# A change to a kernel

A Trainium2 kernel in raw Bass. Each change is traced through the code before it is run; then its result is given, and at the end why.

## The inputs

From the reference program:

~~~python
D_MODEL = 2048
BATCH = 1
SEQ = 256
DEPTH = 2
CHUNK = 64
N_LEFT_CHUNKS = 8
BAND = (N_LEFT_CHUNKS + 1) * CHUNK
A_HEADS = 16
A_HEAD_DIM = 64
A_WIDTH = A_HEADS * A_HEAD_DIM
MAX_REL = 128
N_REL = 2 * MAX_REL + 1
S5_WIDTH = D_MODEL // 2
S5_GROUP = 16
S5_GROUPS = S5_WIDTH // S5_GROUP
S5_STATE = 64
DT_MIN = 0.001
DT_MAX = 0.1
C_HEADS = 16
C_HEAD_DIM = 128
C_WIDTH = C_HEADS * C_HEAD_DIM
Q_BLOCK = 128
EVEN_MIX = A_WIDTH + S5_WIDTH
W_IN_EVEN = 3 * A_WIDTH + S5_WIDTH + A_WIDTH + S5_WIDTH
W_IN_ODD = 3 * C_WIDTH + C_WIDTH + C_HEADS
N_EVEN = (DEPTH + 1) // 2
N_ODD = DEPTH // 2
EPS = 1e-6
N_EVEN_2 = (DEPTH + 1) // 2
N_ODD_2 = DEPTH // 2
NORM_EPS = 1e-6
NEG_INF = -1e30
FORCE_SCORE = 1e30
TINY = 1e-30
D_A = D_MODEL
A_DK = 128
A_HEADS_2 = D_A // 128
A_DV = D_A // A_HEADS_2
A_QK = A_HEADS_2 * A_DK
A_CHUNK = 64
D_B = D_MODEL
B_HEADS = 16
B_DH = D_B // B_HEADS
B_KV = 4
B_HPG = B_HEADS // B_KV
B_KVW = B_KV * B_DH
CMP_LEN = 32
CMP_STRIDE = 16
SEL_LEN = 64
def setup_inputs(seed=0):
    out = dict(first_inputs(seed))
    for name, value in second_inputs(seed + 1).items():
        if name != "x":
            out[name + "_2"] = value
    return out
def setup_inputs(seed=0):
    import zlib
    import numpy as np
    out = dict(_drawn_inputs(seed))
    spreads = {}
    factors = {'norm_even_g': 3.808,
     's5_lambda_re': 64.0,
     's5_lambda_im': 33.88,
     's5_log_dt': 34.128,
     's5_b_re': 47.48,
     's5_b_im': 48.336,
     's5_c_re': 47.368,
     's5_c_im': 48.808,
     'w_glu': 3.265,
     'b_glu': 33.26,
     'norm_odd_g': 8.0}
    for name, (base, spread) in spreads.items():
        noise = np.random.default_rng([zlib.crc32(name.encode()), seed]).standard_normal(out[name].shape)
        drawn = base * np.exp(spread * noise) if base else spread * noise
        out[name] = __import__('jax').numpy.asarray(drawn.astype(out[name].dtype))
    for name, factor in factors.items():
        out[name] = (out[name] * factor).astype(out[name].dtype)
    return out
~~~

## The kernel

This version passes the check below. Parts that the changes do not touch are left out, as marked.

~~~python
from contextlib import ExitStack
import math
import numpy as np
import concourse.bass as bass
from concourse import mybir
F32 = mybir.dt.float32
U32 = mybir.dt.uint32
ALU = mybir.AluOpType
ACT = mybir.ActivationFunctionType
AX_X = mybir.AxisListType.X
P = 128
T = 256
D = 2048
KT = D // P
HALF = P
RING = 7
SLOTS = 10
TILES = 16
SLOT = TILES * P
# ... lines 20 to 22 left out
HEADS = 16
# ... lines 24 to 26 left out
NCMP = 15
CMP_LEN, CMP_STRIDE = 32, 16
RGB = 10
CHUNK = 64
# ... lines 31 to 34 left out
LEVEL_ORDER = (LEVELS,) + tuple(range(LEVELS))
# ... lines 36 to 50 left out
ds = bass.ds
# ... lines 52 to 67 left out
class Steps:
# ... lines 69 to 71 left out
    def mark(self, instruction):
        instruction.then_inc(self.sem, 1)
        self.n += 1
        return instruction
    def settle(self):
        self.eng.wait_ge(self.sem, self.base + self.i * self.per + self.n)
    def enter(self, i, per):
        self.base, self.n, self.i, self.per = self.base + self.n, 0, i, per
    def leave(self, times):
        assert self.n == self.per, f"{self.sem}: {self.n} steps per turn, not {self.per}"
        self.base, self.n, self.i, self.per = self.base + times * self.per, 0, 0, 0
class Load:
    def __init__(self, slot, src, width, freed, others=0):
        self.slot, self.src, self.width, self.freed, self.others = slot, src, width, freed, others
class Phase:
    def __init__(self, turns, units, loads, scratch=()):
        self.turns, self.units, self.loads, self.scratch = turns, units, loads, scratch
class Fast:
    def __init__(self, ph, pairs, kh, first, one_set=False):
        self.ph, self.pairs, self.kh, self.first, self.one_set = ph, pairs, kh, first, one_set
# ... lines 92 to 95 left out
def plan(phases):
    units = 0
    landed = [0] * SLOTS
    last = [0] * SLOTS
# ... lines 100 to 114 left out
        ph.scratch_free = {s: last[s] for s in ph.scratch}
# ... lines 116 to 123 left out
def program(nc, a, out):
    with ExitStack() as ctx:
        def sb(name, shape, dt=F32):
            return ctx.enter_context(nc.sbuf_tensor(name, shape, dt))
        def signal(name):
            s = ctx.enter_context(nc.semaphore(name))
            signals.append(s)
            return s
        signals = []
        psum = ctx.enter_context(nc.psum_tensor("psum", [P, 8, 512], F32))
        bank = [psum[:, n, :] for n in range(8)]
# ... lines 135 to 137 left out
        mix = sb("mix", [P, 32, T])
# ... lines 139 to 146 left out
        ident, ones = ccol("ident"), ccol("ones")
# ... lines 148 to 164 left out
        gate = sb("gate", [P, T])
        gz = sb("gz", [P, T])
        wide_a = sb("wide_a", [P, 8, T])
        wide_b = sb("wide_b", [P, 8, T])
# ... lines 169 to 176 left out
        w6 = sb("w6", [P, 2, 2, T])
        small = sb("small", [P, 256])
        cur = sb("cur", [P, 32])
# ... lines 180 to 193 left out
        hgrn = Phase(HEADS, 9, [Load((0, 1, 2, 4)[n], tiles("w_hgrn", n), SLOT, 6 + n) for n in range(4)], (3,))
# ... lines 195 to 203 left out
        first, rest = four("w_out4", (0, 1, 2, 3)), [Load(8 + n, tiles("w_out4b", n), 8 * P, 7 * n + 7)
                                                     for n in range(2)]
# ... lines 206 to 209 left out
        fast_h = Fast(hgrn, ((0, 1, None),), 8, 48, True)
# ... lines 211 to 228 left out
        fast_h.spare, fast_h.spare_slots = [wides[2][:, 0:HALF_SLOT], wides[2][:, HALF_SLOT:SLOT], lower(3)], (3, 3, 3)
# ... lines 230 to 232 left out
        def weights(f, q, part, j):
            n0, n1, more = f.pairs[q]
# ... lines 235 to 239 left out
        def pieces(f, q):
            n0, n1, more = f.pairs[q]
            lo, hi = (f.ph.loads[n].slot for n in (n0, n1))
            out = [([lower(lo), at(lo, HALF_SLOT, SLOT), lower(hi), at(hi, HALF_SLOT, SLOT)],
                    [s[:, 0:HALF_SLOT] for s in f.spare])]
            if more is not None:
                e, w = f.ph.loads[more].slot, (f.kh - 8) * P
                out.append(([at(e, n * w, (n + 1) * w) for n in range(4)],
                            [s[:, 0:w] for s in f.spare_rest]))
            return out
# ... lines 250 to 256 left out
        sums_h = [sums_in(mix_flat[:, 16 * T:32 * T], 8)[:, f] for f in range(4)]
# ... lines 258 to 265 left out
        q_two, k_two, v_two, z_two, gate_two = w2, w5, w8, w6[:, 0, :, :], w6[:, 1, :, :]
        keys_two, values_two, queries, zs = w5, w8, (w6[:, 0, :, :], w6[:, 1, :, :]), (w9, w2)
        near_low, near_high, head_gate = qT[:, 0:P], kT, (gate, vN)
        wide_b_flat = wide_b[:, :, :].rearrange("p k t -> p (k t)")
# ... lines 270 to 272 left out
        raw, raw_last = mix[:, 16:32, :], mix[:, 0:16, :]
        fq, far_part = prob[:, :, 0:T], w6[:, 1, 1, 0:P]
        z_rg, z_gate = prob[:, :, 0:T], w6[:, 1, :, :]
        landed = [ctx.enter_context(nc.semaphore(f"landed{s}")) for s in range(SLOTS)]
        used = ctx.enter_context(nc.semaphore("used"))
# ... lines 278 to 282 left out
        def done(ph, i, unit):
            return ph.base + i * ph.units + unit
        def wait_load(pe, ph, i, n):
            ld = ph.loads[n]
            pe.wait_ge(landed[ld.slot], ld.land0 + i * ld.land_per)
        def tile(ph, n, t):
            return at(ph.loads[n].slot, t * P, (t + 1) * P)
# ... lines 290 to 301 left out
        sums_made, forms_made = signal("sums_made"), signal("forms_made")
# ... lines 303 to 327 left out
        hf_in, hf_exp, hf_split, hf_ln, hb_ready = (signal(n) for n in (
            "hf_in", "hf_exp", "hf_split", "hf_ln", "hb_ready"))
        hq_tanh, hq_used, hv_ready, hg_tanh, hg_used = (signal(n) for n in (
            "hq_tanh", "hq_used", "hv_ready", "hg_tanh", "hg_used"))
# ... lines 332 to 337 stand in the diff
        gate_exp = signal("gate_exp")
        ckv_ready, cblk_ready, c_tanh, c_silu, c_out, c_kept = (signal(n) for n in (
            "ckv_ready", "cblk_ready", "c_tanh", "c_silu", "c_out", "c_kept"))
# ... lines 341 to 354 left out
        fl = wide_a[0:16, 0:4, :]
# ... lines 356 to 374 left out
        def after(n):
            return n + CREDIT
        def spans(eng, lv):
            m = 1 << lv
            bv = w5[:, 1, :].rearrange("p (n c m) -> p n c m", c=2, m=m)
            dv = wide_a[:, lv, :].rearrange("p (n c m) -> p n c m", c=2, m=m)
            ref = bv[:, :, 0, m - 1:m].to_broadcast([P, P // m, m])
            yield eng.tensor_tensor(dv[:, :, 0, :], ref, bv[:, :, 0, :], ALU.subtract)
            yield eng.tensor_tensor(dv[:, :, 1, :], bv[:, :, 1, :], ref, ALU.subtract)
        @block.sync
        def _(sp):
            def fill(ph, ld, i, first):
                if ld.src is None:
# ... lines 388 to 390 left out
                    sp.dma_start(ring[:, ld.slot, 0:512], a["s5_bc"][ds(i, 1)].rearrange("a p n -> (a p) n"))\
                        .then_inc(landed[ld.slot], 16)
                    for e in range(2):
                        rows = a["rel"][ds(2 * i + e, 1)].rearrange("a p n -> (a p) n")
                        sp.dma_start(ring[:, ld.slot, 512 + e * T:768 + e * T], rows)\
                            .then_inc(landed[ld.slot], 16)
# ... lines 397 to 403 left out
                sp.dma_start(at(ld.slot, 0, ld.width), ld.src(i)).then_inc(landed[ld.slot], 16)
# ... lines 405 to 410 left out
            fill(even1, even1.loads[0], 0, True)
            sp.dma_start(con[:, square_mats:], a["consts"][:, square_mats:]).then_inc(con_in, 16)
            for ph in phases:
                for ld in sorted(ph.loads[1 if ph is even1 else 0:], key=lambda ld: ph is not out4 or ld.slot < RING):
                    fill(ph, ld, 0, True)
                if ph.turns > 1:
                    with sp.Fori(1, ph.turns) as i:
                        for ld in ph.loads:
# ... lines 419 to 424 left out
        def _(pe):
            def product(ph, i, n, dst, k0=0, k1=KT, h_from=None):
                if k0 == 0:
                    wait_load(pe, ph, i, n)
                for k in range(k0, k1):
                    if h_from is not None:
                        pe.wait_ge(h_ready, after(h_from + k + 1))
                    mm = pe.matmul(dst[:, 0:T], tile(ph, n, k), h[:, k, :], start=k == 0, stop=k == KT - 1)
                if k1 == KT:
                    mm.then_inc(used, 1)
            def values(ph, i, n, dst):
                wait_load(pe, ph, i, n)
                for tt in range(2):
                    for k in range(KT):
                        mm = pe.matmul(dst[:, tt * P:(tt + 1) * P], h[:, k, tt * P:(tt + 1) * P], tile(ph, n, k),
# ... lines 440 to 443 left out
                pe.matmul(bank[7][:, 0:T], ones, ssq[:, :], start=True, stop=True).then_inc(sum_ready, 1)
            def norm_pair(out_n):
                pe.wait_ge(ssq_ready, after(out_n + 1))
# ... lines 447 to 457 stand in the diff
                for k in range(KT):
                    if k % 4 == 0:
                        pe.wait_ge(squares, after(k // 4 + 1))
                    mm = pe.matmul(bank[7][:, 0:T], ones, mix[:, k, :], start=k == 0, stop=k == KT - 1)
                mm.then_inc(sum_ready, 1)
            def block_products(f, i, q, act, sums, sums_needed, late=None, banks_free=(), hooks=(), begun=0,
# ... lines 464 to 466 left out
                first, second, third = (bank[f.bank(q) + n][:, 0:P] for n in range(3))
                early, later = slice(0, P), slice(P, T)
                def run(unit, dst, weight, tokens, new, k0=0, k1=kh):
                    for j in range(k0, k1):
                        stationary, moving = (tokens(j), weight(j)) if tokens_out else (weight(j), tokens(j))
                        mm = pe.matmul(dst, stationary, moving, start=new and j == 0,
# ... lines 473 to 484 left out
                if f.pairs[q][2] is not None:
                    wait_load(pe, ph, i, f.pairs[q][2])
                pe.wait_ge(first_read, after(2 * g))
                upto = kh if late is None else late[0]
# ... lines 489 to 491 left out
                pe.wait_ge(forms_made, after(2 * g + 1))
                pe.wait_ge(sums_made, after(sums_needed - 2 if late is None else late[3]))
                pe.wait_ge(later_read, after(5 * g - 1))
                run(2, second, form(0), lambda j: sums[1][:, j], True, 0, upto)
                pe.wait_ge(later_read, after(5 * g))
                third_upto = kh if late is None else max(upto - 4, 1)
                run(3, third, form(1), lambda j: sums[0][:, j], True, 0, third_upto)
                if late is not None:
                    next_load, _, next_rest = f.pairs[1]
                    wait_load(pe, ph, i, next_load)
                    if next_rest is not None:
# ... lines 503 to 509 left out
                    run(2, second, form(0), lambda j: sums[1][:, j], True, upto)
                    run(3, third, form(1), lambda j: sums[0][:, j], True, third_upto)
                pe.wait_ge(sums_made, after(sums_needed - 1))
                pe.wait_ge(later_read, after(5 * g + 1))
                run(4, second, block(2), lambda j: sums[2][:, j], False)
                pe.wait_ge(first_read, after(2 * g + 1))
                run(5, first, block(1), lambda j: act(1, j, early), False)
                pe.wait_ge(forms_made, after(2 * g + 2))
                pe.wait_ge(later_read, after(5 * g + 2))
                run(6, second, form(2), lambda j: act(1, j, later), False)
                pe.wait_ge(sums_made, after(sums_needed))
                pe.wait_ge(later_read, after(5 * g + 3))
                run(7, third, block(3), lambda j: sums[3][:, j], False)
# ... lines 523 to 643 left out
            unscaled(lambda k: at(7, k * HEADS, (k + 1) * HEADS), bank[6][0:HEADS, 0:T], raw, KT, lambda: norm(0))
# ... lines 645 to 683 left out
            with pe.Fori(1, TWO_HEADS) as i:
# ... lines 685 to 687 left out
            def levels(j, positions):
                for pos in positions:
                    lv = LEVEL_ORDER[pos]
                    if pos == 0:
                        pe.wait_ge(w_low, after(j + 1))
                    if pos == 5:
                        pe.wait_ge(w_high, after(8 * j + 8))
                    pe.wait_ge(lv_used, after(8 * j + max(pos - 2, 0)))
                    dst = bank[LEVEL_BANKS[pos % 3]][:, 0:T]
                    for b in range(2):
                        cols = slice(b * P, (b + 1) * P)
                        if lv < LEVELS:
                            mm = pe.matmul(dst[:, cols], wide_b[:, lv, cols], wide_b[:, lv, cols],
                                           start=True, stop=True)
                        else:
# ... lines 703 to 709 stand in the diff
                pe.wait_ge(lv_used, after(8 * j + 8))
                pe.wait_ge(att_ready, after(j + 1))
                pe.wait_ge(hv_ready, after(j + 1))
                pe.matmul(bank[5][:, 0:P], small[:, 0:P], vN[:, 0:P], start=True, stop=True)
# ... lines 714 to 728 stand in the diff
                                       stop=k == KT - 1)
                    mm.then_inc(used, 6)
                    pe.wait_ge(h_ready, after(3 * KT))
                else:
                    j = i - 1
# ... lines 734 to 750 stand in the diff
            product(cmp_in, 0, 0, bank[0], 0, 4)
            levels(last, (0, 1, 2))
            product(cmp_in, 0, 0, bank[0], 4, 8)
# ... lines 754 to 759 stand in the diff
            product(cmp_in, 0, 1, bank[1], 0, 4)
            attend(last)
            product(cmp_in, 0, 1, bank[1], 4, KT)
            turn_output(last)
            with pe.Fori(1, GROUPS) as i:
                for n in range(2):
                    pe.wait_ge(ckv_ready, after(2 * i + n - 1))
                    product(cmp_in, i, n, bank[n])
            wait_load(pe, gates, 0, 0)
            for tt in range(2):
                for k in range(KT):
                    mm = pe.matmul(bank[6][:, tt * P:(tt + 1) * P], h[:, k, tt * P:(tt + 1) * P],
                                   at(3, k * 48, k * 48 + P), start=k == 0, stop=k == KT - 1)
            mm.then_inc(used, 1)
            for n in range(2):
                pe.wait_ge(cblk_ready, after(n + 1))
                blk = (wide_a, wide_c)[n].rearrange("p k t -> p (k t)")
# ... lines 777 to 784 left out
            def compress_out():
                wait_load(pe, cmp_w1, 0, 4)
                pe.wait_ge(h_mixed, after(HEADS))
# ... lines 788 to 801 left out
            def scores(i, e):
# ... lines 803 to 807 left out
                for tt in range(2):
                    mm = pe.matmul(bank[3 + tt][:, 384:384 + NCMP], query[:, tt * P:(tt + 1) * P], kc_cur[:, 0:NCMP],
                                   start=True, stop=True)
                mm.then_inc(s_ready, 1)
            def turn(i, e):
# ... lines 813 to 815 left out
                for tt in range(2):
                    mm = pe.transpose(bank[5 + tt][0:NCMP, 384:512], prob_c[:, tt, :], ident)
# ... lines 818 to 884 left out
        def _(s):
# ... lines 886 to 892 left out
            def norm_pair():
                st.mark(s.activation(unused[:, :], ccol("ones", 0, 1), ACT.Abs_reciprocal_sqrt))
                st.settle()
                s.wait_ge(pair_mean, after(1))
                s.activation(rstd[:, :], nv, ACT.Abs_reciprocal_sqrt).then_inc(rms_guess, 1)
                s.wait_ge(final_mean, after(1))
                s.activation(sq[:, 0, :], ssq[:, :], ACT.Abs_reciprocal_sqrt).then_inc(final_guess, 1)
            def keep_raw(block, g, dst):
                s.activation(dst, block, ACT.Copy, scale=g).then_inc(raw_ready, 1)
            def first_reads(f, i, q, dst, added=None, between=None):
                n_pair = f.number(i, q)
                s.wait_ge(used, done(f.ph, i, 7 * q + 1))
# ... lines 905 to 908 left out
                s.wait_ge(used, done(f.ph, i, 7 * q + 5))
# ... lines 910 to 912 left out
            def block_reads(f, turns, first, x_before, tail=None, g=None, x_raw=None, scaled=None,
                            between=None):
# ... lines 915 to 963 left out
            s.activation(s5t[:, 0, :], pcol("log_dt"), ACT.Exp).then_inc(s5_act, 1)
            s.wait_ge(sp_in, after(1))
            st.mark(s.activation(rgt[:, 1, :], rgt[:, 0, :], ACT.Exp, scale=-1.0))
            s.activation(lbt[:, 1, :], lbt[:, 0, :], ACT.Exp).then_inc(sp_exp, 1)
            s.wait_ge(s5_mid, after(1))
            s.activation(s5[:, 0, 0:32], s5t[:, 1, :], ACT.Exp).then_inc(s5_act, 1)
# ... lines 970 to 972 left out
            for c in range(4):
                s.wait_ge(x_in[c], 16)
                s.activation(mix[:, 4 * c:4 * c + 4, :], x[:, 4 * c:4 * c + 4, :], ACT.Square).then_inc(squares, 1)
# ... lines 976 to 979 left out
            with s.Fori(0, PAIRS) as i:
                s.wait_ge(used, done(even1, i, 1))
# ... lines 982 to 984 left out
                s.wait_ge(used, done(even1, i, 2))
# ... lines 986 to 993 left out
                s.wait_ge(used, done(even1, i, 3))
                s.activation(kT[:, :], bank[0][:, 0:T], ACT.Copy).then_inc(k_ready, 1)
                s.wait_ge(used, done(even1, i, 4))
# ... lines 997 to 1001 left out
                s.wait_ge(used, done(even1, i, 5))
                s.activation(gate[:, :], bank[0][:, 0:T], ACT.Tanh, scale=0.5).then_inc(za_tanh, 1)
# ... lines 1004 to 1006 left out
                s.wait_ge(used, done(even1, i, 6))
# ... lines 1008 to 1010 left out
            for b in range(8):
                s.wait_ge(used, done(glu, 0, b + 1))
# ... lines 1013 to 1018 left out
            st.mark(s.activation(fl[:, 2, :], fl[:, 1, :], ACT.Exp, scale=-1.0))
            st.settle()
            s.activation(fl[:, 3, :], fl[:, 2, :], ACT.Ln, bias=ccol("ones", 0, 1)[0:16, :]).then_inc(f_ln, 1)
            def two_heads(i, first):
# ... lines 1023 to 1031 left out
                s.wait_ge(used, done(odd1, i, 22))
# ... lines 1033 to 1037 left out
                s.wait_ge(used, done(odd1, i, 26))
# ... lines 1039 to 1043 left out
            with s.Fori(1, TWO_HEADS) as i:
                two_heads(i, False)
            s.wait_ge(g_made, after(1))
            block_reads(fast2, 4, 0, 8, 1, g_both, raw_last, pcol("g_final"))
            norm_pair()
            def gate_of(j):
                s.wait_ge(used, done(hgrn, j, 9))
                s.wait_ge(hq_used, after(j + 1))
                s.activation(gate[:, :], bank[1][:, 0:T], ACT.Tanh, scale=0.5).then_inc(hg_tanh, 1)
            def keep_far(j):
                s.wait_ge(att_far, after(j + 1))
                s.activation(far_part, bank[4][:, 0:P], ACT.Copy).then_inc(att_ready, 1)
            def squares_of(j):
                s.wait_ge(ho_ready, after(j + 1))
                for tt in range(2):
                    st.mark(s.activation(w6[:, 1, 0, tt * P:(tt + 1) * P], bank[5][:, tt * P:(tt + 1) * P], ACT.Square,
                                         accum_out=stat[:, 0, tt, 0:1]))
# ... lines 1061 to 1063 left out
            def guess_of():
                st.settle()
                s.activation(stat[:, 2, :, 0], stat[:, 1, :, 0], ACT.Exp, scale=-0.5).then_inc(ho_guess, 1)
            def head(i, first):
                st.enter(0 if first else i - 1, 1 if first else 4)
                f_pair = fast_h.number(i, 0)
                if not first:
                    first_reads(fast_h, i, 0, fq, None, lambda: keep_far(i - 1))
                    squares_of(i - 1)
                s.wait_ge(hf_in, after(i + 1))
                s.activation(w2[:, 1, :], w2[:, 0, :], ACT.Exp, scale=-1.0).then_inc(hf_exp, 1)
                s.wait_ge(later_read, after(5 * f_pair + 5))
                s.wait_ge(hg_used, after(i))
                s.activation(gate[:, :], fq[:, 1, :], ACT.Tanh, scale=0.5).then_inc(hq_tanh, 1)
                if not first:
                    log_of()
                s.wait_ge(hf_split, after(i + 1))
                st.mark(s.activation(w8[:, 0, :], w4[:, 0, :], ACT.Ln))
                s.activation(w8[:, 1, :], w4[:, 1, :], ACT.Ln, scale=1.0 / SPLIT).then_inc(hf_ln, 1)
                if not first:
# ... lines 1084 to 1094 stand in the diff
                head(i, False)
            keep_far(HEADS - 1)
            squares_of(HEADS - 1)
            log_of()
            guess_of()
            with s.Fori(0, GROUPS) as i:
                for n in range(2):
                    s.wait_ge(used, done(cmp_in, i, n + 1))
                    s.activation(wide_b[:, ds(i + 4 * n, 1), :].rearrange("p a t -> p (a t)"), bank[n][:, 0:T],
                                 ACT.Copy).then_inc(ckv_ready, 1)
            s.wait_ge(used, done(gates, 0, 1))
            s.activation(w2[:, 0, 0:96].rearrange("p (a n) -> p a n", a=2),
                         bank[6][:, 0:T].rearrange("p (a n) -> p a n", a=2)[:, :, 0:48], ACT.Exp, scale=-1.0)\
                .then_inc(gate_exp, 1)
            for n in range(2):
                s.wait_ge(used, done(cmp_w1, 0, 2 * n + 2))
# ... lines 1111 to 1113 left out
            def keep_turned(i, e):
                s.wait_ge(pt_ready, after(s_base + 4 * i + e + 1))
                for tt in range(2):
                    s.activation(probT_c[0:NCMP, tt * P:(tt + 1) * P], bank[5 + tt][0:NCMP, 384:512], ACT.Copy)
                for b in range(2):
                    s.activation(probT[:, b, :], bank[5 + b][:, 0:384], ACT.Copy).then_inc(pt_used, 1)
            def head_exps(i, e):
                s.wait_ge(m_ready, after(s_base + 4 * i + e + 1))
                for tt in range(2):
                    s.activation(prob_c[:, tt, :], score_c[:, tt, :], ACT.Exp, bias=stat[:, 1, tt, 0:1], scale=P ** -0.5,
                                 accum_out=stat[:, 2, tt, 0:1])
# ... lines 1125 to 1156 left out
            with s.Fori(1, GROUPS) as i:
                group(i, False)
            block_reads(fast3, 4, 0, 16, between=lambda: keep_turned(GROUPS - 1, 3))
            block_reads(fast3, 4, 4, 16, 2, pcol("g_odd2"), raw_last)
            norm(3)
            def root(i):
                s.wait_ge(rg_v, after(i + 1))
                s.activation(w6[:, 0, :, :], w3[:, :, :], ACT.Sqrt, scale=0.25).then_inc(rg_s, 1)
            def rg_block(i, first):
# ... lines 1166 to 1169 left out
                if not first:
                    first_reads(fast_rg, i, 0, xpad[:, :, 4:T + 4], None, lambda: root(i - 1))
                    s.wait_ge(used, done(rg, i, 8))
# ... lines 1173 to 1181 left out
                s.activation(w5[:, :, :], w5[:, :, :], ACT.Exp, scale=-1.0).then_inc(rg_log, 1)
                s.wait_ge(rg_mixed, after(i))
                if not first:
                    s.wait_ge(used, done(rg, i, 12))
# ... lines 1186 to 1204 left out
        def _(g):
# ... lines 1206 to 1209 left out
            with g.Fori(0, PAIRS) as i:
                for t in range(4):
                    g.wait_ge(rot_used, after(4 * i + t + 1))
                    g.wait_ge(y_ready, after(4 * i + 2 * (t // 2)))
                    g.tensor_tensor(w6[:, t % 2, 0, :], w8[:, 0, :], w9[:, 1, :], ALU.add).then_inc(state_ready, 1)
                    g.tensor_tensor(w6[:, t % 2, 1, :], w9[:, 0, :], w8[:, 1, :], ALU.subtract).then_inc(state_ready, 1)
# ... lines 1216 to 1230 left out
            with g.Fori(0, TWO_HEADS - 1) as i:
                masks(i)
                g.wait_ge(ck_ready, after(4 * i + 4))
                g.dma_start(cum_two, rows[ds(i + 1, 1)].to_broadcast([P, 2, T])).then_inc(cum_in, 16)
            masks(TWO_HEADS - 1)
            with g.Fori(0, HEADS) as i:
# ... lines 1237 to 1244 left out
                last = bv[:, :, 0, CHUNK - 1:CHUNK].to_broadcast([P, 2, CHUNK])
                g.tensor_tensor(dv[:, :, 0, :], last, bv[:, :, 0, :], ALU.subtract).then_inc(span_ready, 1)
# ... lines 1247 to 1267 left out
            g.wait_ge(ho_ready, after(HEADS))
            o_base, s_base = PAIRS + TWO_HEADS, 2 * PAIRS + HEADS
            with g.Fori(0, GROUPS) as i:
# ... lines 1271 to 1274 left out
                g.tensor_copy(kc_cur[:, 0:NCMP], Kc[:, ds(NCMP * i, NCMP)]).then_inc(cur_kv, 1)
# ... lines 1276 to 1289 left out
        def _(v):
            st = Steps(v, step_sem["dve"])
            def then(instruction):
                st.mark(instruction)
                st.settle()
# ... lines 1295 to 1312 left out
            def scale(x_raw, first=None):
                for k, n in ((0, 1), (1, 1), (2, 2), (4, 2), (6, 2), (8, 4), (12, 4)):
                    v.tensor_tensor(h[:, k:k + n, :], x_raw[:, k:k + n, :],
                                    rstd[:, :].unsqueeze(1).to_broadcast([P, n, T]), ALU.mult).then_inc(h_ready, n)
                    if k == 6 and first is not None:
                        v.wait_ge(used, done(first, 0, 1))
                        v.tensor_tensor(bank[0][:, 0:T], bank[0][:, 0:T], rstd[:, :], ALU.mult)\
                            .then_inc(first_scaled, 1)
            def sums(dst, lo, hi, before, only=range(4)):
                at_ = lambda x, n: x[:, :, n * P:(n + 1) * P]
                for n in only:
                    if n == 0:
                        ins = v.tensor_tensor(dst[0], at_(lo, 1), at_(hi, 1), ALU.add)
                    elif n == 1:
                        v.wait_ge(sums_made, after(before + 1))
                        ins = v.tensor_tensor(dst[1], dst[0], at_(lo, 0), ALU.subtract)
                    elif n == 2:
                        ins = v.tensor_tensor(dst[2], at_(lo, 1), at_(lo, 0), ALU.subtract)
                    else:
                        v.wait_ge(sums_made, after(before + 2))
                        ins = v.tensor_tensor(dst[3], at_(hi, 0), dst[1], ALU.subtract)
                    ins.then_inc(sums_made, 1)
            def three_forms(f, i, q, first=False):
                for n in f.pairs[q]:
                    if n is not None:
                        v.wait_ge(landed[f.ph.loads[n].slot], f.ph.loads[n].land0 + i * f.ph.loads[n].land_per)
                if not first:
                    v.wait_ge(used, done(f.ph, i, 7 * q - 4))
                else:
                    for s in f.spare_slots[0:2]:
                        v.wait_ge(used, f.ph.scratch_free[s])
                for (b11, b21, b12, b22), (t2, t1, t4) in pieces(f, q):
                    st.mark(v.tensor_tensor(t1, b12, b11, ALU.subtract))
                    st.mark(v.tensor_tensor(b12, b12, b22, ALU.subtract))
                st.settle()
                for n, ((b11, b21, b12, b22), (t2, t1, t4)) in enumerate(pieces(f, q)):
                    ins = v.tensor_tensor(t2, b22, t1, ALU.subtract)
                    if n == len(pieces(f, q)) - 1:
                        ins.then_inc(forms_made, 1)
                    else:
                        st.mark(ins)
            def fourth_form(f, i, q, first=False):
                g = f.number(i, q)
                v.wait_ge(forms_made, after(2 * g + 1))
                if len(pieces(f, q)) > 1:
                    st.settle()
                if not first:
                    v.wait_ge(used, done(f.ph, i, 7 * q - 1))
                else:
                    for s in f.spare_slots[2:]:
                        v.wait_ge(used, f.ph.scratch_free[s])
                for n, ((b11, b21, b12, b22), (t2, t1, t4)) in enumerate(pieces(f, q)):
                    ins = v.tensor_tensor(t4, b21, t2, ALU.subtract)
                    if n == len(pieces(f, q)) - 1:
                        ins.then_inc(forms_made, 1)
                    else:
                        st.mark(ins)
            def first_sum(f, i, q):
                g = f.number(i, q)
                v.wait_ge(used, done(f.ph, i, 7 * q + 2))
# ... lines 1373 to 1375 left out
            def two_sums(f, i, q, dst):
                g = f.number(i, q)
                second, third = (bank[f.bank(q) + n][:, 0:P] for n in (1, 2))
                v.wait_ge(used, done(f.ph, i, 7 * q + 4))
                v.tensor_tensor(part_c, second, kept, ALU.add).then_inc(later_read, 1)
# ... lines 1381 to 1385 left out
            def fourth_sum(f, i, q, dst):
                v.wait_ge(used, done(f.ph, i, 7 * q + 6))
                v.tensor_tensor(dst[:, 0, P:T], bank[f.bank(q) + 1][:, 0:P], kept, ALU.add).then_inc(later_read, 1)
            def fifth_sum(f, i, q, dst):
                v.wait_ge(used, done(f.ph, i, 7 * q + 7))
# ... lines 1391 to 1477 left out
            v.tensor_tensor(lbt[:, 0, :], pcol("lb"), pcol("lb"), ALU.subtract).then_inc(sp_in, 1)
# ... lines 1479 to 1547 left out
            with v.Fori(0, PAIRS) as i:
# ... lines 1549 to 1551 left out
                v.wait_ge(landed[6], even1.loads[4].land0 + i * even1.loads[4].land_per)
# ... lines 1553 to 1610 left out
                v.scalar_tensor_tensor(mix[:, ds(i, 1), :].rearrange("p a t -> p (a t)"), bank[5][:, 0:T], 0.5,
                                       gz[:, :], ALU.mult, ALU.mult).then_inc(o_used, 1)
# ... lines 1613 to 1645 left out
            v.wait_ge(used, done(forget, 0, 1))
# ... lines 1647 to 1649 left out
            v.sem_inc(forms_made, 2)
            three_forms(fast_odd, 0, 1)
            for e in range(2):
                v.wait_ge(used, done(odd1, 0, 6 + e))
# ... lines 1654 to 1662 left out
            def two_heads(i, first, last):
# ... lines 1664 to 1684 left out
                three_forms(fast_odd, i, 3)
# ... lines 1686 to 1693 left out
                if last:
                    three_forms(fast2, 0, 0)
                else:
                    three_forms(fast_odd, i + 1, 0)
                fourth_sum(fast_odd, i, 3, z_two)
                fifth_sum(fast_odd, i, 3, z_two)
                if last:
# ... lines 1701 to 1707 left out
                mixed = mix[:, 16:32, :].rearrange("p (e n) t -> p n e t", e=2)[:, ds(i, 1)]\
                    .rearrange("p a e t -> p (a e) t")
                v.scalar_tensor_tensor(mixed, bank[7].rearrange("p (e t) -> p e t", e=2), 0.5, gate_two, ALU.mult,
                                       ALU.mult).then_inc(o_used, 1)
                v.wait_ge(o_used, after(PAIRS + i + 1))
                sums([m[:, ds(i, 1), :] for m in sums2], mix[:, ds(16 + i, 1), :], mix[:, ds(24 + i, 1), :], 12 + 4 * i)
            two_heads(0, True, False)
            with v.Fori(1, TWO_HEADS - 1) as i:
                st.enter(i - 1, 14)
                two_heads(i, False, False)
                st.leave(TWO_HEADS - 2)
# ... lines 1719 to 1722 left out
            att = small[:, :].rearrange("p (b t) -> p b t", b=2)
            def from_raw(ph, unit, dst, src, sem, times):
                v.wait_ge(used, done(ph, 0, unit))
                v.tensor_tensor(dst, src[:, 0:T], rstd[:, :], ALU.mult).then_inc(sem, times)
            def forget_in(i, raw=False):
                f_pair = fast_h.number(i, 0)
# ... lines 1729 to 1732 left out
            def keys_of(i):
                st.mark(v.tensor_copy(cur[:, 0:3].unsqueeze(2), lbt[:, 0:3, ds(i, 1)]))
# ... lines 1735 to 1737 left out
                st.mark(v.scalar_tensor_tensor(kk, w2[:, 1, :], cur[:, 2:3], w3[:, 1, :], ALU.mult, ALU.mult))
                then(v.tensor_scalar(w5[:, 0, :], w3[:, 1, :], cur[:, 1:2], cur[:, 0:1], ALU.mult, ALU.add))
                st.mark(v.tensor_scalar(w4[:, 0, :], w5[:, 0, :], SPLIT, None, ALU.max))
                v.tensor_scalar(w4[:, 1, :], w5[:, 0, :], SPLIT, TINY, ALU.min, ALU.max).then_inc(hf_split, 1)
            def queries_of(i):
                v.wait_ge(hq_tanh, after(i + 1))
                v.scalar_tensor_tensor(qs, gate[:, :], 1.0, fq[:, 1, :], ALU.add, ALU.mult).then_inc(hq_used, 1)
            def sums_of_logs(i):
                v.wait_ge(hf_ln, after(i + 1))
                then(v.tensor_tensor(w5[:, 0, :], w8[:, 0, :], w8[:, 1, :], ALU.add))
                v.tensor_tensor_scan(w5[:, 1, :], ccol("chunk"), w5[:, 0, :], 0.0, ALU.mult, ALU.add)\
                    .then_inc(hb_ready, 1)
# ... lines 1750 to 1765 stand in the diff
                        sv = src.rearrange("p (n c m) -> p n c m", c=2, m=m)[:, :, c, :]
                        ins = v.tensor_tensor(dv, dv, sv, ALU.mult)
                        if (lv, c) != (3, 1):
                            st.mark(ins)
                        else:
                            ins.then_inc(w_low, 1)
            def keep_levels(j, positions):
                for pos in positions:
                    lv = LEVEL_ORDER[pos]
                    v.wait_ge(lv_used, after(8 * j + pos))
                    v.wait_ge(lv_ready, after(8 * j + pos + 1))
                    apart(v)
# ... lines 1778 to 1787 stand in the diff
                v.wait_ge(ho_guess, after(j + 1))
                st.mark(v.tensor_copy(cur[:, 3:4], lbt[:, 3, ds(j, 1)]))
                st.mark(v.tensor_scalar(stat[:, 1, :, 1], stat[:, 0, :, 0], 1.0 / P, EPS, ALU.mult, ALU.add))
                then(v.tensor_tensor(r, y, y, ALU.mult))
                then(v.tensor_tensor(r, r, stat[:, 1, :, 1], ALU.mult))
                then(v.tensor_scalar(r, r, -0.5, 1.5, ALU.mult, ALU.add))
                then(v.tensor_tensor(r, r, y, ALU.mult))
                for tt in range(2):
                    ins = v.tensor_scalar(w6[:, 0, 0, tt * P:(tt + 1) * P], bank[5][:, tt * P:(tt + 1) * P],
                                          stat[:, 3, tt, 0:1], None, ALU.mult)
                ins.then_inc(ho_norm, 1)
# ... lines 1799 to 1845 stand in the diff
            refine(sq[:, 0, :], ssq[:, :], sq[:, 1, :])
            for k in range(KT):
                st.mark(v.scalar_tensor_tensor(x[:, k, :], x[:, k, :], pcol("g_final", k, 1), sq[:, 0, :], ALU.mult,
                                               ALU.mult))
            v.wait_ge(ckv_ready, after(2 * GROUPS))
            for n, (dst, pe_name) in enumerate(((wide_a, "pe_k"), (wide_c, "pe_v"))):
                base = wide_b[:, 4 * n, 0:1]
# ... lines 1853 to 1863 left out
            sums(sums_nsa, h[:, 0:8, :], h[:, 8:16, :], 48, range(2))
            three_forms(fast_nsa, 0, 0, True)
            for n in range(2):
# ... lines 1867 to 1870 left out
                if n == 0:
                    v.wait_ge(used, done(cmp_w1, 0, 1))
                    sums(sums_nsa, h[:, 0:8, :], h[:, 8:16, :], 48, range(2, 4))
            s_base, g_base, o_base = 2 * PAIRS + HEADS, TWO_HEADS, PAIRS + TWO_HEADS
            fourth_form(fast_nsa, 0, 0, True)
            def head_max(i, e):
# ... lines 1877 to 1880 left out
                for tt in range(2):
                    st.mark(v.tensor_tensor_reduce(score_c[:, tt, :], bank[3 + tt][:, 384:384 + NCMP],
                                                   near_c[:, tt, :], 1.0, -3e38, ALU.add, ALU.max,
                                                   stat[:, 0, tt, 0:1]))
                for b in range(2):
                    for tt, (cols, mask) in enumerate(((slice(0, P), near_low), (slice(P, 384), near_high[:, :]))):
                        st.mark(v.tensor_tensor_reduce(score[:, b, cols], bank[3 + b][:, cols], mask, 1.0, -3e38,
                                                       ALU.add, ALU.max, stat[:, 0, tt, 1 + b:2 + b]))
                st.settle()
                v.tensor_scalar(stat[:, 1, :, :], stat[:, 0, :, :], -P ** -0.5, None, ALU.mult).then_inc(m_ready, 1)
            def head_probs(i, e):
# ... lines 1892 to 1894 left out
                for tt in range(2):
                    st.mark(v.scalar_tensor_tensor(prob_c[:, tt, :], prob_c[:, tt, :], stat[:, 3, tt, 0:1],
                                                   ccol("seen_c", tt * NCMP, NCMP), ALU.mult, ALU.mult))
                st.mark(normalise(prob[:, 0, :], [stat[:, 3, t, 1:2] for t in range(2)]))
                normalise(prob[:, 1, :], [stat[:, 3, t, 2:3] for t in range(2)]).then_inc(p_ready, 1)
            def head_out(i, e):
# ... lines 1901 to 1903 left out
                v.scalar_tensor_tensor(gz[:, :], head_gate[e % 2][:, :], 1.0, zs[e // 2][:, e % 2, :], ALU.add, ALU.mult)\
# ... lines 1905 to 1907 left out
                v.scalar_tensor_tensor(mix[:, ds(16 + n, 1), :].rearrange("p a t -> p (a t)"),
                                       bank[7][:, (e % 2) * T:(e % 2 + 1) * T], 0.5, gz[:, :], ALU.mult, ALU.mult)\
# ... lines 1910 to 2009 left out
            v.sem_inc(forms_made, 4)
# ... lines 2011 to 2060 left out
def shape_constants():
# ... lines 2062 to 2072 left out
    last = CMP_STRIDE * np.arange(NCMP)[None, :] + CMP_LEN - 1
# ... lines 2074 to 2079 left out
    levels = []
    for lv in range(LEVELS):
# ... lines 2082 to 2091 left out
    def cut(w, first, width=P):
# ... lines 2093 to 2181 left out
~~~

## The check

Each version is built for the chip and then run in the instruction-level simulator with its race detector on. The run must end, and the outputs must be finite and agree with the reference within bounds. A version can fail by a data race, a semaphore race, a deadlock, NaN or inf, wrong values, a read of memory that it has not written, or a refusal by the build. The simulator fills memory that was never written with NaN and refuses most reads of bytes that still belong to an earlier tile.

## Change 1, to the kernel above

~~~diff
--- before.py
+++ after.py
@@ -332,6 +332,7 @@
         span_ready, decay_ready, w_low, w_high = (signal(n) for n in (
             "span_ready", "decay_ready", "w_low", "w_high"))
         span_low, decay_low = signal("span_low"), signal("decay_low")
+        block_made = signal("block_made")
         lv_ready, lv_used, att_far, att_ready = (signal(n) for n in ("lv_ready", "lv_used", "att_far", "att_ready"))
         ho_ready, ho_guess, ho_norm, ht_ready, h_mixed = (signal(n) for n in (
             "ho_ready", "ho_guess", "ho_norm", "ht_ready", "h_mixed"))
@@ -447,11 +448,11 @@
                 pe.matmul(bank[7][:, 0:T], ones, ssq[:, :], start=True, stop=True)
                 pe.matmul(bank[7][:, T:2 * T], ones, square_sum[:, 0, :], start=True, stop=True)\
                     .then_inc(sum_ready, 1)
-            def unscaled(stationary, dst, x_raw, raw_from, between=None):
+            def unscaled(stationary, dst, x_raw, raw_from, between=None, place=4):
                 for k in range(KT):
                     pe.wait_ge(raw_ready, after(raw_from + k + 1))
                     mm = pe.matmul(dst, stationary(k), x_raw[:, k, :], start=k == 0, stop=k == KT - 1)
-                    if between is not None and k == 4:
+                    if between is not None and k == place:
                         between()
                 mm.then_inc(used, 1)
             def norm_of_squares():
@@ -703,7 +704,6 @@
                             mm = pe.matmul(dst[:, cols], kk[:, cols], qs[:, cols], start=True, stop=True)
                     mm.then_inc(lv_ready, 1)
             def far_keys(j):
-                pe.wait_ge(h_mixed, after(j))
                 pe.matmul(bank[4][:, 0:P], wide_b[:, 7, 0:P], wide_b[:, 7, P:T], start=True, stop=True)\
                     .then_inc(att_far, 1)
             def attend(j):
@@ -714,15 +714,24 @@
                 pe.matmul(bank[5][:, P:T], small[:, P:T], vN[:, P:T], start=True, stop=False)
                 pe.matmul(bank[5][:, P:T], far_part, vN[:, 0:P], start=False, stop=True).then_inc(ho_ready, 1)
             def turn_output(j):
+                pe.wait_ge(h_mixed, after(j))
                 pe.wait_ge(ho_norm, after(j + 1))
                 for tt in range(2):
-                    mm = pe.transpose(bank[4][:, tt * P:(tt + 1) * P], w6[:, 0, 0, tt * P:(tt + 1) * P], ident)
+                    mm = pe.transpose(bank[4][:, T + tt * P:T + (tt + 1) * P], w6[:, 0, 0, tt * P:(tt + 1) * P], ident)
                 mm.then_inc(ht_ready, 1)
-            def head(i, first):
+            def levels_and_block(j):
+                levels(j, (5, 6))
+                pe.wait_ge(block_made, after(j + 1))
+            def far_and_output(j, second):
+                levels(j, (7,))
+                far_keys(j)
+                if not second:
+                    turn_output(j - 1)
+            def head(i, first, second=False):
                 f_pair = fast_h.number(i, 0)
                 if first:
                     wait_load(pe, hgrn, 0, 0)
-                    unscaled(lambda k: tile(hgrn, 0, k), bank[0][:, 0:T], raw_last, 2 * KT, lambda: norm_pair(1))
+                    unscaled(lambda k: tile(hgrn, 0, k), bank[0][:, 0:T], raw_last, 2 * KT, lambda: norm_pair(1), 10)
                     wait_load(pe, hgrn, 0, 1)
                     for k in range(KT):
                         mm = pe.matmul(bank[1][:, 0:T], tile(hgrn, 1, k), raw_last[:, k, :], start=k == 0,
@@ -734,17 +743,15 @@
                     pe.wait_ge(hv_ready, after(i))
                     block_products(fast_h, i, 0, of_h, sums_h, 48, None, ((hg_used, after(i)),),
                                    ((1, lambda: levels(j, (0, 1, 2))), (2, lambda: levels(j, (3, 4))),
-                                    (3, lambda: levels(j, (5, 6))), (4, lambda: (levels(j, (7,)), far_keys(j))),
+                                    (3, lambda: levels_and_block(j)), (4, lambda: far_and_output(j, second)),
                                     (5, lambda: attend(j))))
                 pe.wait_ge(first_read, after(2 * f_pair + 2))
                 values(hgrn, i, 2, bank[0])
                 pe.wait_ge(later_read, after(5 * f_pair + 5))
-                product(hgrn, i, 3, bank[1], 0, 8)
-                if not first:
-                    turn_output(i - 1)
-                product(hgrn, i, 3, bank[1], 8, KT)
+                product(hgrn, i, 3, bank[1])
             head(0, True)
-            with pe.Fori(1, HEADS) as i:
+            head(1, False, True)
+            with pe.Fori(2, HEADS) as i:
                 head(i, False)
             last = HEADS - 1
             pe.wait_ge(hv_ready, after(HEADS))
@@ -754,6 +761,7 @@
             levels(last, (3, 4, 5))
             product(cmp_in, 0, 0, bank[0], 8, 12)
             levels(last, (6, 7))
+            turn_output(last - 1)
             far_keys(last)
             product(cmp_in, 0, 0, bank[0], 12, KT)
             pe.wait_ge(hg_used, after(HEADS))
@@ -1084,11 +1092,16 @@
                     guess_of()
                 s.wait_ge(used, done(hgrn, i, 8))
                 s.activation(vN[:, :], bank[0][:, 0:T], ACT.Copy).then_inc(hv_ready, 1)
-                s.wait_ge(span_low, after(i + 1))
-                s.activation(wide_b[:, 0:4, :], wide_a[:, 0:4, :], ACT.Exp).then_inc(decay_low, 1)
+                for n in range(2):
+                    s.wait_ge(span_low, after(2 * i + n + 1))
+                    s.activation(wide_b[:, 2 * n:2 * n + 2, :], wide_a[:, 2 * n:2 * n + 2, :], ACT.Exp)\
+                        .then_inc(decay_low, 1)
+                if first:
+                    gate_of(i)
                 s.wait_ge(span_ready, after(12 * i + 12))
                 s.activation(wide_b[:, 4:8, :], wide_a[:, 4:8, :], ACT.Exp).then_inc(decay_ready, 1)
-                gate_of(i)
+                if not first:
+                    gate_of(i)
                 st.leave(1 if first else HEADS - 1)
             head(0, True)
             with s.Fori(1, HEADS) as i:
@@ -1750,16 +1763,16 @@
                 v.wait_ge(hb_ready, after(i + 1))
                 for lv in range(4):
                     for n, ins in enumerate(spans(v, lv)):
-                        if (lv, n) != (3, 1):
+                        if (lv % 2, n) != (1, 1):
                             st.mark(ins)
                         else:
                             ins.then_inc(span_low, 1)
             def low_decays(i):
-                st.mark(v.memset(small[:, :], 0.0))
                 st.settle()
                 v.wait_ge(hq_used, after(i + 1))
-                v.wait_ge(decay_low, after(i + 1))
                 for lv in range(4):
+                    if lv % 2 == 0:
+                        v.wait_ge(decay_low, after(2 * i + lv // 2 + 1))
                     m = 1 << lv
                     for c, src in ((0, kk), (1, qs)):
                         dv = wide_b[:, lv, :].rearrange("p (n c m) -> p n c m", c=2, m=m)[:, :, c, :]
@@ -1778,10 +1791,11 @@
                     src = bank[LEVEL_BANKS[pos % 3]][:, 0:T].rearrange("p (b t) -> p b t", b=2)
                     mask = ccol("level", lv * P, P).bitcast(U32).unsqueeze(1).to_broadcast([P, 2, P])
                     v.copy_predicated(att, mask, src).then_inc(lv_used, 1)
+            def head_of(j):
+                return mix[:, ds(j, 1), :].rearrange("p a t -> p (a t)")
             def output_gate(j):
-                v.wait_ge(h_mixed, after(j))
                 v.wait_ge(hg_tanh, after(j + 1))
-                v.scalar_tensor_tensor(gz[:, :], gate[:, :], 1.0, bank[1][:, 0:T], ALU.add, ALU.mult)\
+                v.scalar_tensor_tensor(head_of(j), gate[:, :], 1.0, bank[1][:, 0:T], ALU.add, ALU.mult)\
                     .then_inc(hg_used, 1)
             def output_norm(j):
                 y, r = stat[:, 2, :, 0], stat[:, 3, :, 0]
@@ -1799,47 +1813,78 @@
             def mixed(j):
                 v.wait_ge(hg_used, after(j + 1))
                 v.wait_ge(ht_ready, after(j + 1))
-                v.scalar_tensor_tensor(mix[:, ds(j, 1), :].rearrange("p a t -> p (a t)"), bank[4][:, 0:T],
-                                       cur[:, 3:4], gz[:, :], ALU.mult, ALU.mult).then_inc(h_mixed, 1)
-            def head(i, last):
-                output_gate(i - 1)
+                v.scalar_tensor_tensor(head_of(j), bank[4][:, T:2 * T], cur[:, 3:4], head_of(j), ALU.mult, ALU.mult)\
+                    .then_inc(h_mixed, 1)
+            def two_forms(i, first=False):
+                for n in range(2):
+                    v.wait_ge(landed[hgrn.loads[n].slot], hgrn.loads[n].land0 + i * hgrn.loads[n].land_per)
+                if not first:
+                    v.wait_ge(used, done(hgrn, i - 1, 3))
+                else:
+                    v.wait_ge(used, hgrn.scratch_free[3])
+                (b11, b21, b12, b22), (t2, t1, t4) = pieces(fast_h, 0)[0]
+                then(v.tensor_tensor(t1, b12, b11, ALU.subtract))
+                v.tensor_tensor(t2, b22, t1, ALU.subtract).then_inc(forms_made, 1)
+            def new_block():
+                (b11, b21, b12, b22), _ = pieces(fast_h, 0)[0]
+                v.tensor_tensor(b12, b12, b22, ALU.subtract).then_inc(block_made, 1)
+            def state(i):
+                v.wait_ge(ho_ready, after(i))
+                st.mark(v.memset(small[:, :], 0.0))
+            def head(i, second, last):
                 keep_levels(i - 1, (0, 1, 2))
+                if second:
+                    sums(sums_h, h[:, 0:8, :], h[:, 8:16, :], 44, (2,))
+                    new_block()
                 first_sum(fast_h, i, 0)
                 keep_levels(i - 1, (3, 4))
+                if second:
+                    sums(sums_h, h[:, 0:8, :], h[:, 8:16, :], 44, (3,))
+                else:
+                    output_norm(i - 2)
+                keep_levels(i - 1, (5, 6))
                 fourth_form(fast_h, i, 0)
-                keep_levels(i - 1, (5, 6))
                 two_sums(fast_h, i, 0, fq)
                 keep_levels(i - 1, (7,))
+                if not second:
+                    mixed(i - 2)
                 fourth_sum(fast_h, i, 0, fq)
                 forget_in(i)
+                state(i)
                 fifth_sum(fast_h, i, 0, fq)
                 keys_of(i)
                 queries_of(i)
                 sums_of_logs(i)
-                output_norm(i - 1)
+                low_decays(i)
                 if not last:
-                    three_forms(fast_h, i + 1, 0)
-                low_decays(i)
-                mixed(i - 1)
+                    two_forms(i + 1)
+                output_gate(i)
+                if not last:
+                    new_block()
             v.sem_inc(forms_made, 2)
             from_raw(hgrn, 1, fq[:, 0, :], bank[0], first_read, 2)
             forget_in(0, True)
+            st.mark(v.memset(small[:, :], 0.0))
             scale(raw_last)
             keys_of(0)
             from_raw(hgrn, 7, fq[:, 1, :], bank[1], later_read, 5)
             queries_of(0)
             sums_of_logs(0)
+            low_decays(0)
             v.wait_ge(h_ready, after(3 * KT))
-            sums(sums_h, h[:, 0:8, :], h[:, 8:16, :], 44)
-            three_forms(fast_h, 1, 0, True)
-            low_decays(0)
-            with v.Fori(1, HEADS - 1) as i:
-                st.enter(i - 1, 30)
-                head(i, False)
-                st.leave(HEADS - 2)
-            head(HEADS - 1, True)
-            output_gate(HEADS - 1)
-            keep_levels(HEADS - 1, range(8))
+            sums(sums_h, h[:, 0:8, :], h[:, 8:16, :], 44, (0, 1))
+            two_forms(1, True)
+            output_gate(0)
+            head(1, True, False)
+            with v.Fori(2, HEADS - 1) as i:
+                st.enter(i - 2, 28)
+                head(i, False, False)
+                st.leave(HEADS - 3)
+            head(HEADS - 1, False, True)
+            output_norm(HEADS - 2)
+            keep_levels(HEADS - 1, (0, 1, 2, 3, 4, 5))
+            mixed(HEADS - 2)
+            keep_levels(HEADS - 1, (6, 7))
             output_norm(HEADS - 1)
             mixed(HEADS - 1)
             v.wait_ge(final_guess, after(1))
~~~

### Trace

1. Hunks in order.
 - `block_made` is a new semaphore.
 - `unscaled` gains `place`.
 - `far_keys` loses `wait_ge(h_mixed, after(j))`, and `turn_output` gains it. The transposes move from bank 4 columns 0:T to T:2T.
 - PE hooks 3 and 4 change, `head(1)` is unrolled, and `turn_output` runs one turn later. The epilogue gains `turn_output(last - 1)`.
 - ACT splits the low exp in two, and `gate_of(0)` moves ahead of the high exp.
 - DVE: `span_low` and `decay_low` count 2 per turn. The `small` memset moves to `state`.
 - The gate product goes into `mix[:, j]` instead of `gz`. `three_forms` splits into `two_forms` and `new_block`. Sums 2 and 3 move into `head(1)`. Steps per turn go from 30 to 28.

2. Does 28 hold? `three_forms` with one piece marked 2; `two_forms` marks 1: minus 1. The spans had 8 instructions with 1 carrying `span_low`; now 2 carry it: minus 1. `low_decays` loses the memset mark and `state` gains it: zero. The sum is 30 - 2 = 28. ACT's marks are untouched at 4. Closed by `st.enter(i - 2, 28)` and `st.leave(HEADS - 3)`, which covers turns 2 to 14, 13 trips.

3. `span_low` and `decay_low`: increments fall at (lv, n) = (1,1) and (3,1). ACT waits for 2i+1 and then 2i+2. DVE waits for `2 * i + lv // 2 + 1` at lv 0 and 2. Turn 0 waits for 1 and 2, turn 1 for 3 and 4, turn 15 for 31 and 32. ACT's write of `wide_b` levels 0 to 3 follows DVE's `keep_levels(i - 1, (7,))`, which needs `lv_ready` 8i, so PE has finished those levels. Closed.

4. Forms. t1 = b12 - b11 and t2 = b22 - t1 are written before b12 becomes b12 - b22. Unit 4 multiplies `block(2)` by `sums[2]`, and is the only product that needs the changed b12. Units 2 and 3 use t2 and t1. Unit 4 follows hook 3 if hooks run after their unit; the hook code is left out.
 `block_made` is 1 from `head(1)`, and 2 from that head's tail. PE's turn i needs i, so turn 1 needs 1, turn 2 needs 2, and turn 15 needs 15, made at the tail of turn 14. DVE made the first before `first_sum`, needing only levels 0 to 2 from hook 1. No cycle.

5. t2's DVE reader, `fourth_form(i)`, precedes it on the same queue, and DVE's `settle` waits in `keys_of` and `sums_of_logs` between the two cover that read. The loads' landing waits are kept. Refilling load 1 needs unit 7, and PE passed `block_made` before unit 7, so the in-place write precedes the refill.

6. Sums: `(0, 1)` raise `sums_made` to 46. Unit 2 wants 46, unit 4 wants 47, unit 7 wants 48. `head(1)` makes the third before `first_sum` and the fourth before levels 5 and 6. The last reads `dst[1]` after its wait for 46. h is still intact for turn 1. Closed.

7. `mix[:, j]` as gate store: `raw_last` is `mix[:, 0:16, :]`. Could `output_gate(0)` destroy bytes that PE still wants? It waits for `hg_tanh`, which waits for `done(hgrn, 0, 9)`, after both products that read `raw_last`; `scale(raw_last)` precedes on DVE, which waits for `h_ready` at 3·KT in between. `sums_h` lies in columns from 16T. `mixed(j)` reads the same column after waiting for `hg_used` at j+1. First write before first read; closed. The output gate's `gz` wait is no longer needed, and `gate` is protected by ACT's `hg_used` wait before the query tanh.

8. `small`: `state(i)` waits for `ho_ready` i, which `attend(i - 1)` raises after reading `small`. Then the memset is settled by later `settle` calls before turn i's levels are copied. Does that wait close a cycle? `attend(i - 1)` needs `lv_used` 8i, given by level 7 earlier in this head; `att_ready`, from ACT inside its first reads; and `hv_ready`, from the turn before. None needs `fifth_sum`, which comes after. No cycle.

9. Delayed norm. In turn i DVE runs `output_norm(i - 2)` after levels 3 and 4; `ho_guess` i-1 came from ACT's `head(i - 1)`. PE's hook 4 waits for `ho_norm` i-1 and `h_mixed` i-2 (made in DVE turn i-1). So `attend(i - 1)`, later in PE order, overwrites bank 5 only after the norm has read it. ACT's `squares_of(i - 1)` waits for that `attend`, so `stat` is safe as well. `mixed(i - 2)` waits for `ht_ready` i-1, from hook 4, and follows level 7, which hook 4 also issues first. For turn 2 the numbers are `ho_norm` 1, `h_mixed` 0, `ht_ready` 1.

10. Epilogue: `output_norm(14)`, levels 0 to 5, `mixed(14)`, levels 6 and 7. PE's level 7 needs `lv_used` 8·15+5, given by levels 0 to 4. Then `turn_output(14)` needs `ho_norm` 15, present. `mixed(14)` gets `ht_ready` 15. `attend(15)` needs all eight levels; `turn_output(15)` needs `h_mixed` 15. All met.

11. ACT's first turn: `gate_of(0)` waits for unit 9, whose PE product needs only the later reads and its load. DVE's `output_gate(0)` then passes. The high exp follows. `place=10` delays `norm_pair` behind `raw_ready` 2·KT+11; ACT issues its raw copies in `block_reads` before its own `norm_pair`, so no cycle shows. GpSimd's body is left out and unchanged.

12. Bank 4. `far_keys` writes 0:P, and ACT's `keep_far` reads it after `att_far`. Right behind, PE transposes write T:2T. Is there a wait between? `turn_output(j - 1)` waits only for `h_mixed` and `ho_norm`, not `att_ready`. Bytes are disjoint, but the bank and quadrants are the same. In the epilogue `far_keys(last)` may write 0:P while DVE's `mixed(14)` reads T:2T. The Trainium skill's PSUM page says that two engines on one bank × quadrant in the same cycle raise `PSUM_COLLISION` even at disjoint columns. On the chip this is a real exposure.

13. Does the check judge by bank or bytes? The text names no granularity. The surrounding kernel's `head_out` reads bank 7 by halves `(e % 2) * T`, a layout that suggests half-bank buffering, but its PE waits are left out, so it proves nothing. By bytes, `far_keys(j)` overwrites 0:P only after `attend(j - 1)` waited for `att_ready`, and transposes overwrite T:2T only after `h_mixed`; both orders hold. Whether transposes disturb accumulation: in this phase every bank 4 write starts afresh, so `has_written` clearing does no harm.

14. Counts, waits and arithmetic all close. The riskiest new access is the transpose into bank 4 T:2T. By bytes it is closed by `pe.wait_ge(h_mixed, after(j))`; by bank it is open beside `keep_far` and `mixed`. The forecast is a pass, with a PSUM bank conflict as the leading alternative.

Verdict before the run: it passes the check (chance of passing: 62 in 100).

### Result

The version failed with a data race.

~~~text
PsumBankConflict: PSUM bank conflict (core 0): Activation READ(psum) and the earlier PE WRITE(psum) both use PSUM bank 4, partitions 0-31, and nothing orders them: the earlier instruction is PE instruction #4266 and engine Activation is only synchronized with PE instructions through #4264.
Prior Instruction I-3087 :  PE Matmult out=[dt.float32@psum_set+2432:[[4096, 128], [1, 128]]] in=[dt.float32@con_set+2:[[2638, 128], [1, 128]], dt.float32@w6_set+128:[[1024, 128], [1, 128]]] start_tensor_calc=True stop_tensor_calc=True is_transpose=True tile_size=(128, 128) tile_position=(0, 0)  update:S[ht_ready]++1
Current Instruction I-7392 : ACT Activation wait:S[att_far]>=R[Activation_tmp_7389] out=[dt.float32@w6_set+768:[[1024, 128], [1, 128]]] in=[dt.float32@psum_set+2048:[[4096, 128], [1, 128]], 0, 1, 0] func=ActivationFunctionType.Copy  update:S[att_ready]++1
~~~

## Trying a fix

Step 12 found this: PE #4266 is the second transpose, `psum_set+2432`; ACT's `keep_far` reads `psum_set+2048`, synchronized only through #4264. Transposing first, with `far_keys` waiting for `h_mixed` again, separates both bank 4 pairs, `mixed` included; waiting for `att_ready` in hook 4 could deadlock.

~~~diff
--- before.py
+++ after.py
@@ -705,4 +705,5 @@
                     mm.then_inc(lv_ready, 1)
             def far_keys(j):
+                pe.wait_ge(h_mixed, after(j))
                 pe.matmul(bank[4][:, 0:P], wide_b[:, 7, 0:P], wide_b[:, 7, P:T], start=True, stop=True)\
                     .then_inc(att_far, 1)
@@ -725,7 +726,7 @@
             def far_and_output(j, second):
                 levels(j, (7,))
-                far_keys(j)
                 if not second:
                     turn_output(j - 1)
+                far_keys(j)
             def head(i, first, second=False):
                 f_pair = fast_h.number(i, 0)
@@ -762,5 +763,5 @@
             product(cmp_in, 0, 0, bank[0], 8, 12)
             levels(last, (6, 7))
-            turn_output(last - 1)
+            far_keys_after = turn_output(last - 1)
             far_keys(last)
             product(cmp_in, 0, 0, bank[0], 12, KT)
~~~

Transposes, `mixed(j - 1)`, `far_keys(j)` and `keep_far(j)` now follow one another; `attend(j)` takes `att_ready` before the next transposes. The new wait needs `mixed(j - 1)`, which follows level 7 on DVE and needs only `ht_ready` and `hg_used`, so no cycle shows. The epilogue already transposes first and gains the wait. A second bank conflict or a fault in left-out GpSimd lines could still appear. Chance of passing: 77 in 100.

The patched version passed the check.

The run confirms that the new order passes; no run tested the restored `h_mixed` wait alone, and the patched version was not run on a chip. It cures the fault: in the loop `keep_far(j)` can no longer overlap the transposes or the read in `mixed(j - 1)`, and in the epilogue `far_keys(last)` can no longer overlap `mixed(14)`; all of these use bank 4. "follows level 7" is false in the epilogue, where `mixed(14)` precedes levels 6 and 7. The deadlock remark guesses at left-out lines. The name `far_keys_after` is unused, and the `h_mixed` wait in `turn_output` is now redundant.

## Why change 1 failed

The rule that decides is the Trainium skill's PSUM page, and the message applies it: engines are kept apart by bank and quadrant, so disjoint columns do not help. Before the change, `attend(j)` took `att_ready` between `far_keys(j)` and `turn_output(j)`, and `far_keys` waited for `h_mixed`. On a chip, accesses that overlap in time collide, and the reader mostly gets wrong data (this kernel on a chip: not run).

The trace in hindsight. Step 12 reached the exact pair: "`turn_output(j - 1)` waits only for `h_mixed` and `ho_norm`, not `att_ready`". Step 13 then set it aside with "The text names no granularity" and judged by bytes, although it granted that the half-bank layout of `head_out` proves nothing. The check as printed indeed names no granularity, but the skill's rule is by bank × quadrant. Step 14 therefore ranked an open conflict below a pass. It also calls the transpose open beside `mixed`, but `ht_ready` and `h_mixed` order those two; what the printed lines leave open beside `mixed` is `far_keys(last)` in the epilogue and, in the loop and the epilogue alike, the read in `keep_far(j)` beside the read in `mixed(j - 1)`.

Step 12's second exposure also follows from the printed lines: in the epilogue `far_keys(last)` had no order with the `mixed(14)` read (not seen in a run, since the first conflict stopped it). The patched version closes it, because `far_keys(last)` again waits for `h_mixed`.

To carry over. When a change moves a PSUM access, or drops or reorders a wait around one, check every pair of different engines by bank and quadrant, two reads included; disjoint columns order nothing.
